# A change to a kernel

A Trainium2 kernel in raw Bass. Each change is traced through the code before it is run; then its result is given, and at the end why.

## The inputs

From the reference program:

~~~python
D_MODEL = 2048
BATCH = 1
SEQ = 256
DEPTH = 1
CONV_WIDTH = D_MODEL // 2
CONV_K = 3
HEAD_DIM = 128
ATTN_WIDTH = D_MODEL // 2
N_HEADS = ATTN_WIDTH // HEAD_DIM
D_FF = 4 * D_MODEL
BLOCK_Q = 128
EPS = 1e-6
SPLIT_SIZES = (CONV_WIDTH, CONV_WIDTH, CONV_WIDTH,
               ATTN_WIDTH, ATTN_WIDTH, ATTN_WIDTH,
               N_HEADS, D_MODEL, D_MODEL)
IN_COLS = sum(SPLIT_SIZES)
SPLIT_POINTS = tuple(int(v) for v in np.cumsum(SPLIT_SIZES)[:-1])
ATTN_WIDTH_2 = D_MODEL // 2
ATTN_HEAD_DIM = 128
N_ATTN_HEADS = ATTN_WIDTH_2 // ATTN_HEAD_DIM
SSM_WIDTH = D_MODEL - ATTN_WIDTH_2
SSM_HEAD_DIM = 64
N_SSM_HEADS = SSM_WIDTH // SSM_HEAD_DIM
N_SSM_GROUPS = 2
SSM_HEADS_PER_GROUP = N_SSM_HEADS // N_SSM_GROUPS
D_STATE = 128
SSM_CONV = 4
SSM_CHUNK = 256
SSM_CONV_CH = SSM_WIDTH + 2 * N_SSM_GROUPS * D_STATE
MOBA_BLOCK = 256
MOBA_TOPK = 3
MOBA_Q_CHUNK = 32
REL_BUCKETS = 32
REL_MAX_DIST = 128
FFN_DIM = 5632
FFN_CONV = 3
_drawn_inputs = setup_inputs
def setup_inputs(seed=0):
    out = dict(first_inputs(seed))
    for name, value in second_inputs(seed + 1).items():
        if name != "x":
            out[name + "_2"] = value
    return out
def setup_inputs(seed=0):
    import zlib
    import numpy as np
    out = dict(_drawn_inputs(seed))
    spreads = {}
    factors = {'g_mix': 2.786,
     'b_gate': 8.0,
     'g_mlp': 3.231,
     'g_final': 2.797,
     'b_ada_2': 3.964,
     'norm_mix_g_2': 3.108,
     'rel_bias_2': 3.818,
     'attn_norm_g_2': 5.19,
     'conv_ssm_b_2': 32.357,
     'd_skip_2': 196.433,
     'ssm_norm_g_2': 5.956,
     'norm_ffn_g_2': 3.938,
     'conv_ffn_b_2': 21.662}
    for name, (base, spread) in spreads.items():
        noise = np.random.default_rng([zlib.crc32(name.encode()), seed]).standard_normal(out[name].shape)
        drawn = base * np.exp(spread * noise) if base else spread * noise
        out[name] = __import__('jax').numpy.asarray(drawn.astype(out[name].dtype))
    for name, factor in factors.items():
        out[name] = (out[name] * factor).astype(out[name].dtype)
    return out
~~~

## The kernel

This version passes the check below. Parts that the changes do not touch are left out, as marked.

~~~python
from collections import namedtuple
from contextlib import ExitStack
import numpy as np
import concourse.bass as bass
from concourse import mybir
from concourse.alu_op_type import AluOpType as ALU
F32 = mybir.dt.float32
F32R = mybir.dt.float32r
ACT = mybir.ActivationFunctionType
AX_X = mybir.AxisListType.X
P = 128
T = 256
D = 2048
NC = D // P
# ... lines 15 to 33 left out
POOL_LOWS = 3
VEC_SIZES = [("g_mix", 16), ("g_mlp", 16), ("b_gate", 32), ("conv_w", 24), ("b_f", 8), ("g_final", 16),
# ... lines 36 to 46 left out
STREAM = [("gate", 16), ("conv_in", 16), ("conv_mul", 8), ("v", 8), ("qk", 16), ("gate2", 16), ("branch", 16), ("mix", 16),
          ("ff", FF_GROUPS * GROUP1), ("in2", 20), ("heads", 3 * N_HEADS), ("out2", 16),
          ("ffn", FFN_GROUPS * GROUP2)]
PAIR0, _n = {}, 0
for _name, _size in STREAM:
    PAIR0[_name] = _n
    _n += _size // 2
ADA0 = {"gate": 0, "conv_in": 10, "v": 26, "qk": 32, "mix": 48, "ff": 64}
# ... lines 55 to 57 left out
CHUNKS = {"h%d" % (_i + 1): NC * _i for _i in range(4)}
# ... lines 59 to 64 left out
def build(nc, t):
    with ExitStack() as ctx:
# ... lines 67 to 71 left out
        def sem(name):
            if name not in sems:
                sems[name] = ctx.enter_context(nc.semaphore(name.replace(".", "_")))
            return sems[name]
# ... lines 76 to 79 left out
        X = sb("X", [P, NC, T])
        H = sb("H", [P, NC, 2 * T], F32R)
# ... lines 82 to 116 left out
        def V(name, i=0, n=1):
            return vec[:, bass.ds(VEC_AT[name] + i, n)]
# ... lines 119 to 125 left out
        conv = [work(6), work(7)]
# ... lines 127 to 156 left out
        def xb(i, n=1):
            return flat(X[:, bass.ds(i, n), :])
# ... lines 159 to 161 left out
        def piece(sp, pair, s, tiles, tile_pair, first=False):
            if not first:
                sp.wait_ge(sem("w_split"), 4 * pair + s + 1)
            cols = tiles.shape[2]
            lo, up = (0, PIECE) if s % 2 == 0 else (PIECE, cols)
            if cols < 2 * PIECE:
                cut = (cols // P + 1) // 2 * P
                lo, up = (0, cut) if s % 2 == 0 else (cut, cols)
            src = tiles[bass.ds(2 * tile_pair + s // 2, 1), :, lo:up].rearrange("a p c -> (a p) c")
            sp.dma_start(w_raw[:, s, 0:up - lo], src).then_inc(sem("w_landed%d" % s), 16)
        def stream(sp, pair0, pairs, tiles, tile_pair0):
            with sp.Fori(0, pairs) as i:
                for s in range(4):
                    piece(sp, pair0 + i, s, tiles, tile_pair0 + i)
        def cast_high0(act, A, slot):
            act.wait_ge(sem("w_landed%d" % slot), 16)
            A(w_hi[:, slot, :], w_raw[:, slot, :], ACT.Copy).then_inc(sem("w_high"), 1)
        def load_c_row(engine, n):
            engine.dma_start(c_rows[n], bass.AP(t["c_row"].tensor, n * ADA_K, [[0, P], [1, ADA_K]]))\
                .then_inc(sem("c_landed"), 16)
        def ssm_y(dve, STT, j):
            dve.wait_ge(sem("ssm.out"), 2 * j + 2)
            STT(zb(2 * j), zb(2 * j), V("d_skip", j), bank[5][:, 0:256], ALU.mult, ALU.add)\
                .then_inc(sem("ssm.y"), 1)
# ... lines 186 to 195 stand in the diff
            load_c_row(sp, 0)
            sp.dma_start(wf_raw[:, :, :], t["w_f"]).then_inc(sem("wf_landed"), 16)
            sp.dma_start(con[:, :], t["consts"]).then_inc(sem("con_landed"), 16)
            sp.dma_start(wdt_raw[:, :, :], t["w_dt"]).then_inc(sem("wdt_landed"), 16)
            sp.dma_start(rel[0:REL_BUCKETS, :], t["rel_bias"]).then_inc(sem("con_landed"), 16)
            stream(sp, PAIR0["gate"] + 1, 7, t["w_gate"], 1)
            stream(sp, PAIR0["conv_in"], PAIR0["gate2"] - PAIR0["conv_in"], t["w_z"], 0)
            stream(sp, PAIR0["gate2"], 8, t["w_gate"], 8)
            stream(sp, PAIR0["branch"], 8, t["w_branch"], 0)
            stream(sp, PAIR0["mix"], 8, t["w_mix"], 0)
            sp.wait_ge(sem("branch.operand"), 8 + N_HEADS)
            sp.dma_start(relhot, t["rel_onehot"]).then_inc(sem("hot_landed"), 16)
            with sp.Fori(0, FF_GROUPS) as g:
                stream(sp, PAIR0["ff"] + 16 * g, 8, t["w_ff1"], 8 * g)
                stream(sp, PAIR0["ff"] + 16 * g + 8, 8, t["w_ff2"], 8 * g)
            stream(sp, PAIR0["in2"], PAIR0["out2"] - PAIR0["in2"], t["w_in2"], 0)
            stream(sp, PAIR0["out2"], 8, t["w_out2"], 0)
            with sp.Fori(0, FFN_GROUPS) as g:
                stream(sp, PAIR0["ffn"] + 19 * g, 11, t["w_up"], 11 * g)
                stream(sp, PAIR0["ffn"] + 19 * g + 11, 8, t["w_down"], 8 * g)
            for n, (m, size) in enumerate(OUT_PARTS):
                sp.wait_ge(sem("final.out"), n + 1)
                sp.dma_start(t["out"][:, m:m + size, :], Z[:, m:m + size, :]).then_inc(sem("out_stored"), 16)
            sp.wait_ge(sem("out_stored"), 16 * len(OUT_PARTS))
        @block.tensor
        def _(pe):
            def mm(out, lhsT, rhs, start, stop):
                return nc.tensor.matmul(out, lhsT, rhs, start=start, stop=stop, skip_group_check=True)
            def keep_warm(n):
                for _ in range(n):
                    mm(bank[5][:, :], wn[:, 0:P], wn[:, :], True, True)
            def unit(pair, par, buf, chunks, operand=None, operand_base=0, two_banks=False, between=None, fresh=False):
                cut = FIRST_CHUNKS if chunks == NC else (chunks + 1) // 2
                pe.wait_ge(sem("bank_read"), 2 * (pair - fresh) + par + 1)
                for h, (k0, n) in enumerate(((0, cut), (cut, chunks - cut))):
                    if h and between:
                        between()
                    pe.wait_ge(sem("w_split"), CREDIT + 4 * pair + 2 * par + h + 1)
                    dst = bank[2 * h + par] if two_banks else bank[par]
                    def high(c):
                        start = c == 0 and (h == 0 or two_banks)
                        return mm(dst[:, :], w_hi[:, 2 * par + h, c * P:(c + 1) * P], buf[:, k0 + c, :], start, False)
                    def low(c):
# ... lines 239 to 245 stand in the diff
                            end = low(c)
                        else:
                            low(c)
                            end = high(c)
                    end.then_inc(sem("piece_used"), 1)
            def pair_of_units(pair, *args, **kwargs):
                for par in range(2):
                    unit(pair, par, *args, **kwargs)
            def joined_unit(pair, buf, chunks):
                cut = FIRST_CHUNKS if chunks == NC else (chunks + 1) // 2
                pe.wait_ge(sem("bank_read"), 2 * pair + 2)
                for k in range(chunks):
                    h, c = (0, k) if k < cut else (1, k - cut)
                    if c == 0:
                        pe.wait_ge(sem("w_split"), CREDIT + 4 * pair + 2 + h + 1)
                    high, low = (w[:, 2 + h, c * P:(c + 1) * P] for w in (w_hi, w_lo))
# ... lines 262 to 266 left out
            def token_sums(squares, weight, first=False, done=False):
                for b in range(2):
                    last = mm(bank[4][:, b:b + 1], squares[:, b * P:(b + 1) * P], weight, first and b == 0, done)
                if done:
                    last.then_inc(sem("norm.summed"), 1)
            def spread(name):
                pe.wait_ge(sem("norm.inverse"), NTH[name])
                mm(spread_out, ones[:, :], R[:, :], True, True).then_inc(sem("norm.spread"), 1)
            def pair_high_first(pair, operand_base, pool_base):
                for par in range(2):
                    pe.wait_ge(sem("bank_read"), 2 * pair + par + 1)
                out = bank[2:4]
                for k in range(NC):
                    h, lhs = k // FIRST_CHUNKS, slice(k % FIRST_CHUNKS * P, (k % FIRST_CHUNKS + 1) * P)
                    if k % FIRST_CHUNKS == 0:
                        pe.wait_ge(sem("w_split"), CREDIT + 4 * pair + h + 3)
                    pe.wait_ge(sem("h_high"), operand_base + k + 1)
                    for par in range(2):
                        mm(out[par][:, 0:T], w_hi[:, 2 * par + h, lhs], H[:, k, 0:T], k == 0, False)
                        mm(out[par][:, T:2 * T], w_lo[:, 2 * par + h, lhs], H[:, k, 0:T], False, False)
                first = list(range(2 * POOL_LOWS))
# ... lines 288 to 294 stand in the diff
                        end = mm(out[par][:, T:2 * T], w_hi[:, 2 * par + h, lhs], H[:, k, T:2 * T], False, k == NC - 1)
                        if k == NC - 1:
                            end.then_inc(sem("piece_used"), 2 - par)
                        elif k == FIRST_CHUNKS - 1 and par == 0:
                            end.then_inc(sem("piece_used"), 1)
            def sum_squares(name):
                pe.wait_ge(sem("norm.squares"), NTH[name])
                if NTH[name] > 1 and name != "ng1":
                    pe.wait_ge(sem("norm.root"), NTH[name] - 1)
# ... lines 304 to 310 stand in the diff
            for b in range(2):
                last = mm(bank[6][:, b:b + 1], ss[:, b * P:(b + 1) * P], ones[:, 0:1], b == 0, True)
            last.then_inc(sem("n1.tok"), 1)
            with pe.Fori(2, 8) as i:
                pair_of_units(PAIR0["gate"] + i, H, NC)
            def narrow(w, rows, nth):
                pe.wait_ge(sem("wn_split"), nth)
                for k in range(NC):
                    last = mm(bank[5][0:rows, :], w[:, k, :], H[:, k, :], k == 0, k == NC - 1)
                last.then_inc(sem("soft.rows"), 1)
            def turn_narrow(heads, nth):
                pe.wait_ge(sem("soft.copied"), nth)
                pe.wait_ge(sem("sel_ready"), 2)
                sel = small[0:2 * heads, SEL_AT[heads]:SEL_AT[heads] + heads]
                for b in range(2):
                    out = bank[4][:, b * heads:(b + 1) * heads]
                    mm(out, narrow_rows[0:2 * heads, b * P:(b + 1) * P], sel, b == 0, False)
# ... lines 328 to 330 left out
            pair_of_units(PAIR0["conv_in"], H, NC)
            turn_narrow(8, 1)
            with pe.Fori(1, 8) as i:
                pair_of_units(PAIR0["conv_in"] + i, H, NC)
# ... lines 335 to 339 left out
            with pe.Fori(0, 8) as i:
                pair_of_units(PAIR0["conv_mul"] + i, H, NC)
            with pe.Fori(0, 7) as i:
                pair_of_units(PAIR0["qk"] + i, H, NC)
            def attention(name, tl, k_step, k0, v0, fill, out_sem, out0, ahead):
                def scores(h):
# ... lines 346 to 349 left out
                    q, k = tl.qs[h % 2], zb(k0 + k_step * h)
# ... lines 351 to 383 left out
            attention("at1", at1, 2, 17, 32, lambda h, par: unit(PAIR0["gate2"] + h, par, H, NC), "branch.operand", 8,
                      ahead=lambda: pair_of_units(PAIR0["qk"] + 7, H, NC))
            pair_of_units(PAIR0["branch"], B, NC, "branch.operand", two_banks=True)
            with pe.Fori(1, 8) as i:
                pair_of_units(PAIR0["branch"] + i, B, NC, two_banks=True)
            with pe.Fori(0, 8) as i:
                pair_of_units(PAIR0["mix"] + i, U, NC, "merged")
            unit(PAIR0["ff"], 0, H, NC, "h_ready", CHUNKS["h2"])
            sum_squares("n2")
            unit(PAIR0["ff"], 1, H, NC)
            def ff1(g, first=0):
                with pe.Fori(first, 8) as i:
                    pair_of_units(PAIR0["ff"] + 16 * g + i, H, NC)
            def ff2(g, pairs=8):
                with pe.Fori(0, pairs) as i:
                    pair_of_units(PAIR0["ff"] + 16 * g + 8 + i, U, NC, "ff.u_ready", 16 * g)
# ... lines 400 to 409 left out
            token_sums(ss, epsb[:, 0:1], first=True)
# ... lines 411 to 413 left out
            token_sums(conv[1], ones[:, 0:1], done=True)
# ... lines 415 to 441 left out
            pair_high_first(PAIR0["in2"], CHUNKS["h3"], 0)
            pair_of_units(PAIR0["in2"] + 1, H, NC, fresh=True)
            with pe.Fori(2, 6) as i:
                pair_of_units(PAIR0["in2"] + i, H, NC)
            narrow(wdt, 32, 2)
            pair_of_units(PAIR0["in2"] + 6, H, NC)
            turn_narrow(16, 2)
            pair_of_units(PAIR0["in2"] + 7, H, NC)
            pair_of_units(PAIR0["in2"] + 8, H, NC)
# ... lines 451 to 453 left out
            pair_of_units(PAIR0["in2"] + 9, H, NC)
# ... lines 455 to 496 left out
            def outputs(h):
# ... lines 498 to 501 left out
                elif h % 2 == 0:
# ... lines 503 to 508 left out
            def head_slot(i):
# ... lines 510 to 513 left out
                elif what == 0 and i:
                    between = lambda: turn(h - 1)
                unit(PAIR0["heads"] + i // 2, i % 2, H, NC, between=between)
# ... lines 517 to 527 left out
            def half_unit(pair, slot, half, first=0, end=FIRST_CHUNKS):
                if first == 0:
                    pe.wait_ge(sem("w_split"), CREDIT + 4 * pair + slot + 1)
                for c in range(first, end):
                    k = 8 * half + c
                    if slot == 0:
                        pe.wait_ge(sem("out2.operand"), k + 1)
# ... lines 535 to 553 left out
            token_sums(ss, ones[:, 0:1], first=True)
# ... lines 555 to 566 left out
            with pe.Fori(2, 7) as i:
                pair_of_units(PAIR0["out2"] + i, B, NC)
            def last_pair(name, pair, buf, chunks):
# ... lines 570 to 572 left out
                token_sums(ss, ones[:, 0:1], first=True)
# ... lines 574 to 608 left out
            def ffn_group(g, first=0, down_pairs=8):
                pair = PAIR0["ffn"] + 19 * g
                with pe.Fori(first, FFN_BLOCKS) as i:
                    pair_of_units(pair + i, H, NC)
                first_down(pair + FFN_BLOCKS, FFN_BLOCKS * g)
                with pe.Fori(1, down_pairs) as i:
                    pair_of_units(pair + FFN_BLOCKS + i, U, FFN_BLOCKS)
            pair_high_first(PAIR0["ffn"], CHUNKS["h4"], POOL_LOWS)
            pair_of_units(PAIR0["ffn"] + 1, H, NC, fresh=True)
# ... lines 618 to 624 left out
        def _(act):
# ... lines 626 to 633 left out
            def load_sigmoid():
                A(small[:, 16:17], V("g_mix"), ACT.Sigmoid)
# ... lines 636 to 639 left out
            def take_half(pair, par, scale=1.0, slot=None, other=False):
                used = 2 * par + 2 if slot is None else slot + 1
                act.wait_ge(sem("piece_used"), CREDIT + 4 * pair + used)
                src = bank[par + 2 * other if slot is None else slot]
                A(half[par], src[:, T:2 * T], ACT.Copy, scale=scale).then_inc(sem("halves"), 1)
            def root(name, count=D, eps=0):
                src = bank[bank_of_sum[name]] if name in bank_of_sum else bank[4]
                act.wait_ge(sem("norm.summed"), NTH[name])
                if NTH[name] > 1 and name != "ng1":
                    act.wait_ge(sem("norm.inverse"), NTH[name] - 1)
                out, sums = (token_root, bank[4][:, 0:2]) if name in BY_TOKEN else (src[:, T:2 * T], src[:, 0:T])
                A(out, sums, ACT.Sqrt, bias=epsb[:, eps:eps + 1], scale=1.0 / count).then_inc(sem("norm.root"), 1)
            act.wait_ge(sem("ones_ready"), 1)
            load_sqrt()
            act.wait_ge(sem("gain_landed"), 16)
            def first_chunks(i):
# ... lines 656 to 665 stand in the diff
                A(zb(4 * i, 4), xb(4 * i, 4), ACT.Square).then_inc(sem("x_squares"), 1)
            def c_sigmoid(n):
                act.wait_ge(sem("c_landed"), 16 * n + 16)
                A(c_sigs[n], c_rows[n], ACT.Sigmoid).then_inc(sem("c_sig"), 1)
            def plain(pair, par, chunk=None, ahead=True, cast_ahead=False, scale=1.0):
                if cast_ahead:
                    cast_high(pair + 1, par, 0)
                take_half(pair, par, scale, other=cast_ahead)
                if not cast_ahead:
                    cast_high(pair + 1, par, 0)
                cast_high(pair + 1, par, 1)
                if chunk is not None and ahead:
                    load_ada(chunk + 2, par)
            for par in range(2):
                plain(PAIR0["gate"], par)
                square(2 * par)
                square(2 * par + 1)
            for par in range(2):
                plain(PAIR0["gate"] + 1, par)
# ... lines 685 to 689 left out
            load_ada(ADA0["gate"], 0)
            load_ada(ADA0["gate"] + 1, 1)
# ... lines 692 to 694 left out
            for par in range(2):
                plain(PAIR0["gate"] + 2, par)
            with act.Fori(0, 5) as i:
                for par in range(2):
                    plain(PAIR0["gate"] + 3 + i, par, ADA0["gate"] + 2 * i + par)
# ... lines 700 to 718 left out
            with act.Fori(0, 4) as i:
                for par in range(2):
                    plain(PAIR0["conv_mul"] + i, par)
                    act.wait_ge(sem("conv_mul.y"), 2 * i + par + 1)
                    act.sem_inc(sem("wait_over"), 1)
# ... lines 724 to 787 left out
            with act.Fori(0, 8) as i:
                for par in range(2):
                    pair, m = PAIR0["branch"] + i, 2 * i + par
                    act.wait_ge(sem("branch.gated"), 2 * m + 2)
                    A(sig[par], flat(G[:, bass.ds(m, 1), 0, :]), ACT.Sigmoid, bias=V("b_gate", m)).then_inc(sem("gates_open"), 1)
                    A(wide[par], flat(G[:, bass.ds(m, 1), 1, :]), ACT.Sigmoid, bias=V("b_gate", 16 + m)).then_inc(sem("gates_open"), 1)
# ... lines 794 to 799 left out
                    act.sem_inc(sem("wait_over"), 1)
                    A(ob(U, m, 0), conv[par], ACT.Copy).then_inc(sem("merged_high"), 1)
            c_sigmoid(1)
            with act.Fori(0, 8) as i:
                for par in range(2):
# ... lines 805 to 809 left out
                    A(ob(H, m, 0), xb(m), ACT.Copy, scale=V("g_mlp", m)).then_inc(sem("h_high"), 1)
# ... lines 811 to 813 left out
            def ff1_unit(pair, par, m, u, chunk):
# ... lines 815 to 818 left out
                A(conv[par], wide[par], ACT.Square).then_inc(sem("ff.u_full"), 1)
                cast_high(pair + 1, par, 1)
                load_ada(chunk + 2, par)
            def ff2_unit(pair, par, m, block, chunk, squares=False):
# ... lines 823 to 825 left out
                if squares:
                    act.wait_ge(sem("ff.x"), m + 1)
                    A(wide[par], xb(block), ACT.Square).then_inc(sem("ff.squared"), 1)
                    A(conv[par], xb(block), ACT.Square, scale=V("g_final", block)).then_inc(sem("ff.squared_g"), 1)
                if chunk is not None:
                    load_ada(chunk + 2, par)
            def ff2_last():
                cast_high(PAIR0["in2"], 1, 0)
                act.sem_inc(sem("halves"), 1)
# ... lines 835 to 851 left out
            for k in range(NC):
                act.wait_ge(sem("normed"), k + 1)
                A(H[:, k, 0:T], zb(16 + k), ACT.Identity, bias=mod[:, k:k + 1]).then_inc(sem("h_high"), 1)
            root("n3b")
            def conv_sigmoid(m, par):
                act.wait_ge(sem("in2_conv.conv"), m + 1)
                A(sig[par], conv[par], ACT.Sigmoid).then_inc(sem("in2_conv.sig"), 1)
# ... lines 859 to 866 left out
            def soft_steps():
                A(small[:, 480:496], V("a_log", 0, 16), ACT.Exp).then_inc(sem("a_exp"), 1)
# ... lines 869 to 901 left out
            def take_out(h):
# ... lines 903 to 906 left out
                A(attn_out[:, h, :], bank[7][:, 0:256], ACT.Copy, scale=V("g_attn", h)).then_inc(sem("at2.out"), 1)
# ... lines 908 to 917 left out
            def ssm_high(k):
                act.wait_ge(sem("ssm.normed"), k + 1)
                A(ob(B, k, 0), work(4 + k % 4), ACT.Copy).then_inc(sem("out2.high"), 1)
            def head_slot(i):
# ... lines 922 to 924 left out
                elif what == 0 and i:
# ... lines 926 to 942 left out
            def attn_high(h):
                act.wait_ge(sem("attn.normed"), h + 1)
# ... lines 945 to 958 left out
            def gained(block):
                A(zb(block), xb(block), ACT.Copy, scale=V("g_out", block)).then_inc(sem("down.gained"), 1)
            def last_squares(name, units):
                act.sem_inc(sem("halves"), 1)
                act.wait_ge(sem(name + ".x"), units)
                A(wide[1], xb(NC - 1), ACT.Square).then_inc(sem(name + ".squared"), 1)
            def gated_unit(name, pair, par, m, block, gate, squares, ahead=True, first=False, slot=None):
                if first:
                    cast_high(pair + 1, par, 0)
                take_half(pair, par, mod[:, bass.ds(gate + block, 1)], slot)
# ... lines 969 to 971 left out
                if ahead and not first:
# ... lines 973 to 990 left out
            for k in range(NC):
                act.wait_ge(sem("normed"), NC + k + 1)
                A(H[:, k, 0:T], zb(16 + k), ACT.Identity, bias=mod[:, 48 + k:49 + k]).then_inc(sem("h_high"), 1)
            def ffn_group(g, final, first=False):
                pair = PAIR0["ffn"] + 19 * g
                load_sigmoid()
                def up(i, cast_ahead=False, other=False):
# ... lines 998 to 1003 left out
                    act.wait_ge(sem("up.conv"), 2 * FFN_BLOCKS * g + 2 * i + 1)
                    A(sig[0], conv[0], ACT.Sigmoid).then_inc(sem("up.sig"), 1)
# ... lines 1006 to 1010 left out
                up(0, cast_ahead=True, other=first)
# ... lines 1012 to 1016 left out
                for par in range(2):
                    gated_unit("down", pair, par, 16 * g + par, par, 80, final, first=True)
# ... lines 1019 to 1023 left out
            ffn_group(0, False, first=True)
# ... lines 1025 to 1031 left out
        def _(dve):
# ... lines 1033 to 1039 left out
            def split_low(pair, par, h):
                slot = 2 * par + h
                dve.wait_ge(sem("w_high"), 4 * pair + slot + 1)
                TT(w_lo[:, slot, :], w_raw[:, slot, :], w_hi[:, slot, :].bitcast(F32), ALU.subtract)\
# ... lines 1044 to 1064 left out
                dve.wait_ge(sem("norm.inverse"), NTH[name])
            def inverse_by_token(name):
                dve.wait_ge(sem("norm.root"), NTH[name])
                link(v.reciprocal(token_inverse, token_root))
                TT(R[:, :].rearrange("p (b t) -> p b t", b=2), ident.unsqueeze(1).to_broadcast([P, 2, P]),
                   token_inverse.unsqueeze(2).to_broadcast([P, 2, P]), ALU.mult).then_inc(sem("norm.inverse"), 1)
                dve.wait_ge(sem("norm.spread"), 1 + BY_TOKEN.index(name))
            v.memset(epsb[:, 0:1], EPS)
            v.memset(epsb[:, 1:2], EPS * EPS)
            v.memset(rel[REL_BUCKETS:REL_BUCKETS + 1, :], 1.0).then_inc(sem("rel_ones"), 1)
            v.memset(ones[:, :], 1.0).then_inc(sem("ones_ready"), 1)
            dve.sem_inc(sem("w_split"), CREDIT)
            dve.sem_inc(sem("piece_used"), CREDIT)
            dve.sem_inc(sem("bank_read"), 2)
            dve.sem_inc(sem("ada_acc"), 1)
            dve.sem_inc(sem("ada_credit"), 1)
            dve.wait_ge(sem("gain_landed"), 16)
# ... lines 1082 to 1094 stand in the diff
                if chunk is not None:
                    add_ada(chunk, 0, par)
                n = add_halves(pair, par, total[par])
                split_low(pair + 1, par, 0)
                dve.wait_ge(sem("bank_read"), n)
                TT(out, total[par], scale, ALU.mult).then_inc(sem(name + ".out"), 1)
                split_low(pair + 1, par, 1)
            def raw_unit(pair, par):
                add_halves(PAIR0["gate"] + pair, par, flat(G[:, pair:pair + 1, par, :]))
                split_low(PAIR0["gate"] + pair + 1, par, 0)
                split_low(PAIR0["gate"] + pair + 1, par, 1)
            def add_squares(n, size, other):
                dve.wait_ge(sem("x_squares"), n)
                link(TT(zb(0, size), zb(0, size), zb(other, size), ALU.add))
            raw_unit(0, 0)
            add_squares(2, 4, 4)
# ... lines 1111 to 1119 left out
            plain_normed("gate", PAIR0["gate"] + 2, 0, flat(G[:, 2:3, 0, :]))
            dve.wait_ge(sem("bank_read"), 2 + 2 * PAIR0["gate"] + 4)
            first_gates = G[:, 0:2, :, :].rearrange("p a b t -> p (a b) t")
            TT(first_gates, first_gates, R[:, :].unsqueeze(1).to_broadcast([P, 4, T]), ALU.mult)\
                .then_inc(sem("gate.out"), 4)
            link(TT(R_squared, R[:, :], R[:, :], ALU.mult))
            plain_normed("gate", PAIR0["gate"] + 2, 1, flat(G[:, 2:3, 1, :]))
            dve.wait_ge(sem("gate.out"), 6)
# ... lines 1128 to 1130 left out
            TT(wf[:, :, 8:16], wf_raw, wf[:, :, 0:8].bitcast(F32), ALU.subtract).then_inc(sem("wn_split"), 1)
            silu_row(0)
            with dve.Fori(0, 5) as i:
                for par in range(2):
                    plain_normed("gate", PAIR0["gate"] + 3 + i, par, flat(G[:, bass.ds(i + 3, 1), par, :]),
                                 ADA0["gate"] + 2 * i + par)
# ... lines 1137 to 1148 left out
            TT(wdt[:, :, 16:32], wdt_raw, wdt[:, :, 0:16].bitcast(F32), ALU.subtract).then_inc(sem("wn_split"), 1)
# ... lines 1150 to 1152 left out
            for b in range(2):
                s = slice(8 * b, 8 * b + 8)
                link(STT(y[:, s], bank[4][:, s], small[:, 2 + b:3 + b], V("b_f", 0, 8), ALU.mult, ALU.add))
# ... lines 1156 to 1159 left out
            STT(logf, y, 0.0, l, ALU.min, ALU.subtract).then_inc(sem("f.logs"), 1)
# ... lines 1161 to 1163 left out
            with dve.Fori(0, 4) as i:
                for par in range(2):
# ... lines 1166 to 1172 left out
                    TS(conv[par], u, V("conv_w", 16 + m), None, ALU.mult).then_inc(sem("tap"), 1)
                    dve.wait_ge(sem("tap"), 3 * m + 1)
                    STT(conv[par][:, 1:T], u[:, 0:T - 1], V("conv_w", 8 + m), conv[par][:, 1:T], ALU.mult, ALU.add)\
                        .then_inc(sem("tap"), 1)
                    dve.wait_ge(sem("tap"), 3 * m + 2)
                    STT(conv[par][:, 2:T], u[:, 0:T - 2], V("conv_w", m), conv[par][:, 2:T], ALU.mult, ALU.add)\
                        .then_inc(sem("tap"), 1)
                    dve.wait_ge(sem("tap"), 3 * m + 3)
                    TT(wide[par], conv[par], zb(2 * m), ALU.mult).then_inc(sem("conv_mul.y"), 1)
                    split_low(pair + 1, par, 1)
                    dve.wait_ge(sem("conv_mul.high"), m + 1)
                    TT(ob(B, m, 1), wide[par], ob(B, m, 0).bitcast(F32), ALU.subtract).then_inc(sem("branch.operand"), 1)
# ... lines 1185 to 1194 left out
            def attention(name, tl, fill, out_sem):
# ... lines 1196 to 1213 left out
                def finish(h):
                    dve.wait_ge(sem(name + ".high"), h + 1)
                    TT(ob(B, 8 + h, 1), bank[7][:, 0:256], ob(B, 8 + h, 0).bitcast(F32), ALU.subtract)\
# ... lines 1217 to 1229 left out
            attention("at1", at1, lambda h, par: plain_normed(
                "gate", PAIR0["gate2"] + h, par, flat(G[:, 8 + h:9 + h, par, :]), total=gate_total), "branch.operand")
            dve.sem_inc(sem("branch.gated"), 4)
            with dve.Fori(0, 8) as i:
                for par in range(2):
# ... lines 1235 to 1237 left out
                    TT(conv[par], bank[2 + par][:, 0:T], half2[par], ALU.add).then_inc(sem("bank_read"), 1)
# ... lines 1239 to 1241 left out
                    dve.wait_ge(sem("bank_read"), 2 + 2 * pair + par + 1)
                    TT(total[par], total[par], sig[par], ALU.mult).then_inc(sem("branch.gated"), 1)
                    TT(conv[par], conv[par], wide[par], ALU.mult).then_inc(sem("branch.gated"), 1)
                    dve.wait_ge(sem("branch.gated"), 4 + 2 * m + 2)
                    TT(conv[par], total[par], conv[par], ALU.add).then_inc(sem("merge"), 1)
                    split_low(pair + 1, par, 1)
                    dve.wait_ge(sem("merged_high"), m + 1)
                    TT(ob(U, m, 1), conv[par], ob(U, m, 0).bitcast(F32), ALU.subtract).then_inc(sem("merged"), 1)
            after_branch[0] = True
            def clear_ss(name):
                if name == "ff":
                    v.memset(ssg, 0.0).then_inc(sem("ff.ssg"), 1)
                v.memset(ss[:, :], 0.0).then_inc(sem(name + ".ss"), 1)
            def add_square(name, par, local):
                dve.wait_ge(sem(name + ".squared"), local + 1)
                dve.wait_ge(sem(name + ".ss"), local + 1)
# ... lines 1258 to 1263 stand in the diff
                    add_ada(ADA0["mix"] + m, 0, par)
                    n = add_halves(pair, par, total[par])
                    dve.wait_ge(sem("bank_read"), n)
                    TT(xb(m), xb(m), total[par], ALU.add).then_inc(sem("mix.x"), 1)
                    split_low(pair + 1, par, 0)
                    split_low(pair + 1, par, 1)
                    dve.wait_ge(sem("h_high"), CHUNKS["h2"] + m + 1)
                    dve.wait_ge(sem("mix.x"), m + 1)
                    STT(ob(H, m, 1), xb(m), V("g_mlp", m), ob(H, m, 0).bitcast(F32), ALU.mult, ALU.subtract)\
                        .then_inc(sem("h_ready"), 1)
                    add_square("mix", par, m)
            dve.wait_ge(sem("mix.ss"), 1 + NC)
            dve.sem_inc(sem("norm.squares"), 1)
            inverse("n2")
            def ff_group(g, final):
                pair = PAIR0["ff"] + 16 * g
                with dve.Fori(0, 8) as i:
                    for par in range(2):
# ... lines 1282 to 1289 left out
                        TT(ob(U, u, 1), conv[par], ob(U, u, 0).bitcast(F32), ALU.subtract).then_inc(sem("ff.u_ready"), 1)
# ... lines 1291 to 1293 left out
                def second(i, par):
# ... lines 1295 to 1305 left out
                    if final:
# ... lines 1307 to 1309 left out
                        TT(ssg, ssg, conv[par], ALU.add).then_inc(sem("ff.ssg"), 1)
# ... lines 1311 to 1315 left out
            def modulation(first, end):
                cols = slice(first, end)
                link(TT(mod[:, cols], ada_sum[:, cols], ada_sum[:, ADA_BLOCKS + first:ADA_BLOCKS + end], ALU.add))
                link(TT(mod[:, cols], mod[:, cols], V("b_ada", first, end - first), ALU.add))
            for g in range(FF_GROUPS):
                if g == FF_GROUPS - 1:
                    dve.wait_ge(sem("ada_acc"), 1 + ADA0["ff"] + 32 * g)
                    modulation(0, 48)
                    STT(small[:, 24:25], V("g_final", NC - 1), V("g_final", NC - 1), epsb[:, 0:1], ALU.mult, ALU.add)
                    link(STT(g1[:, :], mod[:, 16:32], 1.0, V("g_mix2", 0, 16), ALU.add, ALU.mult))
                    link(TT(g1[:, :], g1[:, :], V("g_final", 0, 16), ALU.mult))
# ... lines 1327 to 1333 left out
            STT(conv[1], xb(NC - 1), small[:, 24:25], xb(NC - 1), ALU.mult, ALU.mult).then_inc(sem("ff.squared_g"), 1)
            dve.sem_inc(sem("bank_read"), 1)
            dve.sem_inc(sem("norm.squares"), 2)
            def modulated(gain, shift, chunks, normed, pair):
                for k in range(NC):
                    STT(zb(16 + k), xb(k), gain[:, k:k + 1], spread_out, ALU.mult, ALU.mult).then_inc(sem("normed"), 1)
                    if k == 3:
                        split_low(pair, 1, 1)
                dve.sem_inc(sem("h_ready"), POOL_LOWS)
                for k in range(POOL_LOWS, NC):
                    dve.wait_ge(sem("h_high"), chunks + k + 1)
                    dve.wait_ge(sem("normed"), normed + k + 1)
                    STT(H[:, k, T:2 * T], zb(16 + k), mod[:, shift + k:shift + k + 1], H[:, k, 0:T].bitcast(F32),
                        ALU.add, ALU.subtract).then_inc(sem("h_ready"), 1)
            inverse_by_token("n3")
            modulated(g1, 0, CHUNKS["h3"], 0, PAIR0["in2"])
# ... lines 1350 to 1363 left out
            def conv_unit(pair, par, m, out, split_ahead=False):
# ... lines 1365 to 1367 left out
                TS(conv[par], u, V("ssm_w", 36 + m), V("ssm_b", m), ALU.mult, ALU.add).then_inc(sem("tap"), 1)
                for d in range(1, 4):
                    dve.wait_ge(sem("tap"), TAPS["in2_conv"] + 3 * m + d)
                    step = STT(conv[par][:, d:T], u[:, 0:T - d], V("ssm_w", 36 - 12 * d + m), conv[par][:, d:T],
                               ALU.mult, ALU.add)
                    step.then_inc(sem("tap" if d < 3 else "in2_conv.conv"), 1)
                split_low(pair + 1, par, 1)
                dve.wait_ge(sem("in2_conv.sig"), m + 1)
                dve.wait_ge(sem("in2_conv.conv"), m + 1)
                TT(out, conv[par], sig[par], ALU.mult).then_inc(sem("in2_conv.out"), 1)
            def channels_and_gate(i, split_ahead=False):
# ... lines 1379 to 1382 left out
                dve.sem_inc(sem("in2.z_raw"), 1)
# ... lines 1384 to 1397 left out
            link(STT(g2[:, :], mod[:, 64:80], 1.0, V("g_ffn", 0, 16), ALU.add, ALU.mult))
# ... lines 1399 to 1405 left out
            for b in range(2):
                s = slice(16 * b, 16 * b + 16)
                link(TT(y[:, s], bank[4][:, s], V("dt_bias", 0, 16), ALU.add))
# ... lines 1409 to 1465 left out
            def ssm_normed(k):
                if k >= 4:
                    dve.wait_ge(sem("out2.operand"), k - 3)
                STT(work(4 + k % 4), zb(2 * k), V("g_ssm", k), R_group[k // 4], ALU.mult, ALU.mult)\
                    .then_inc(sem("ssm.normed"), 1)
            def ssm_low(k):
                dve.wait_ge(sem("out2.high"), k + 1)
                TT(ob(B, k, 1), work(4 + k % 4), ob(B, k, 0).bitcast(F32), ALU.subtract).then_inc(sem("out2.operand"), 1)
            def head_slot(i):
# ... lines 1475 to 1482 left out
                if i < NC:
                    STT(xb(i), xb(i), V("g_final", i), R2, ALU.mult, ALU.mult).then_inc(sem("n3.x"), 1)
# ... lines 1485 to 1490 left out
                dve.sem_inc(sem("at2.qkv"), 1)
# ... lines 1492 to 1510 left out
            def attn_normed(h, n):
                TT(attn_out[:, h:h + n, :], attn_out[:, h:h + n, :], spread_out.unsqueeze(1).to_broadcast([P, n, T]), ALU.mult)\
                    .then_inc(sem("attn.normed"), n)
            def attn_low(h, n):
                dve.wait_ge(sem("out2.high"), 8 + h + n)
                TT(B[:, 8 + h:8 + h + n, T:2 * T], attn_out[:, h:h + n, :], B[:, 8 + h:8 + h + n, 0:T].bitcast(F32), ALU.subtract)\
                    .then_inc(sem("out2.operand"), n)
# ... lines 1518 to 1532 left out
            def gated(name, pair, par, m, block, gate, squares, ahead=True, first=False, slot=None):
                if first:
# ... lines 1535 to 1538 left out
                STT(total[par], src[:, 0:T], mod[:, bass.ds(gate + block, 1)], half[par], ALU.mult, ALU.add)\
                    .then_inc(sem("bank_read"), 1)
                if ahead and not squares and not first:
# ... lines 1542 to 1547 left out
                if ahead and squares and not first:
# ... lines 1549 to 1553 left out
            def gated_last(name, pair, gate, units):
                joined_result(pair)
                STT(xb(NC - 1), bank[1][:, 0:T], mod[:, gate + NC - 1:gate + NC], xb(NC - 1), ALU.mult, ALU.add)\
                    .then_inc(sem(name + ".x"), 1)
                dve.wait_ge(sem(name + ".x"), units)
                dve.sem_inc(sem("bank_read"), 1)
# ... lines 1560 to 1570 left out
            modulated(g2, 48, CHUNKS["h4"], NC, PAIR0["ffn"])
            def ffn_conv(pair, par, m, n):
                dve.wait_ge(sem("bank_read"), n)
                u = total[par]
                TS(conv[par], u, V("ffn_w", 176 + m), V("ffn_b", m), ALU.mult, ALU.add).then_inc(sem("tap"), 1)
                dve.wait_ge(sem("tap"), TAPS["up"] + 2 * m + 1)
                STT(conv[par][:, 1:T], u[:, 0:T - 1], V("ffn_w", 88 + m), conv[par][:, 1:T], ALU.mult, ALU.add)\
                    .then_inc(sem("tap"), 1)
                dve.wait_ge(sem("tap"), TAPS["up"] + 2 * m + 2)
                STT(conv[par][:, 2:T], u[:, 0:T - 2], V("ffn_w", m), conv[par][:, 2:T], ALU.mult, ALU.add)\
                    .then_inc(sem("up.conv"), 1)
            def ffn_group(g, final, first=False):
                pair = PAIR0["ffn"] + 19 * g
                def up(i, split_ahead=False, other=False):
# ... lines 1585 to 1594 left out
                    TT(wide[1], conv[0], sig[0], ALU.mult).then_inc(sem("up.silu"), 1)
# ... lines 1596 to 1599 left out
                    dve.wait_ge(sem("up.conv"), m + 2)
                    TT(wide[0], wide[1], conv[1], ALU.mult).then_inc(sem("up.act"), 1)
                    dve.wait_ge(sem("u_high"), FF_GROUPS * FF_BLOCKS + j + 1)
                    TT(ob(U, i, 1), wide[0], ob(U, i, 0).bitcast(F32), ALU.subtract).then_inc(sem("ffn.u_ready"), 1)
                    split_low(pair + i + 1, 1, 1)
                up(0, split_ahead=True, other=first)
# ... lines 1606 to 1610 left out
                for par in range(2):
                    gated("down", pair, par, 16 * g + par, par, 80, final, first=True)
# ... lines 1613 to 1617 left out
            ffn_group(0, False, first=True)
            with dve.Fori(1, FFN_GROUPS - 1) as g:
                ffn_group(g, False)
            ffn_group(FFN_GROUPS - 1, True)
            gated_last("down", PAIR0["ffn"] + 19 * FFN_GROUPS - 1, 80, FFN_GROUPS * NC)
            inverse_by_token("n5")
            dve.wait_ge(sem("down.gained"), NC)
            for m, size in OUT_PARTS:
                TT(Z[:, m:m + size, :], Z[:, m:m + size, :], spread_out.unsqueeze(1).to_broadcast([P, size, T]), ALU.mult)\
                    .then_inc(sem("final.out"), 1)
        @block.gpsimd
        def _(pool):
            def gate_row(h):
                if h == 1:
                    pool.wait_ge(sem("ada_acc"), 1 + ADA0["qk"] + 16)
                if h >= 2:
                    pool.wait_ge(sem("at1.biased"), h - 1)
                row = bass.AP(t["gate_rows"].tensor, h * 384, [[0, P], [1, 384]])
                pool.dma_start(key_bias[h % 2], row).then_inc(sem("row_landed%d" % (h % 2)), 16)
# ... lines 1637 to 1642 stand in the diff
            pool.wait_ge(sem("rows_stored"), 16)
            for h in range(N_HEADS):
                gate_row(h)
                mask_row(h)
            def modulated_low(shift, chunks, normed):
                for k in range(POOL_LOWS):
                    pool.wait_ge(sem("normed"), normed + k + 1)
# ... lines 1650 to 1656 stand in the diff
            pool.wait_ge(sem("relrow_ready"), 1)
            pool.dma_start(t["rel_rows"], relrow.unsqueeze(1).to_broadcast([N_HEADS, 23, REL_W])).then_inc(sem("rows_stored"), 16)
            pool.wait_ge(sem("rows_stored"), 32)
            def bias_rows(h):
                if h >= 2:
                    pool.wait_ge(sem("at2.biased"), 2 * h - 2)
                rows = bass.AP(t["rel_rows"].tensor, h * 23 * REL_W + 127, [[REL_W - 16, 8], [REL_W - 1, 16], [1, 256]])
                pool.dma_start(relb[h % 2], rows).then_inc(sem("relb_landed%d" % (h % 2)), 16)
            def decay_row(h):
                if h >= 2:
                    pool.wait_ge(sem("ssm.exp"), h - 1)
                row = bass.AP(t["dec_rows"].tensor, h * 384, [[0, P], [1, 384]])
                pool.dma_start(at2.dec[h % 2], row).then_inc(sem("row_landed%d" % (h % 2)), 16)
            def decay_exponents(h):
                pool.wait_ge(sem("row_landed%d" % (h % 2)), 16 * (N_HEADS // 2 + h // 2 + 1))
                before, behind, later = (dec_cols[:, n, h:h + 1] for n in range(3))
                tile = at2.dec[h % 2]
                nc.gpsimd.tensor_scalar(tile[:, 0:128], tile[:, 0:128], before, 0.0, ALU.subtract, ALU.min)
                nc.gpsimd.tensor_scalar(tile[:, 128:256], tile[:, 128:256], behind, 0.0, ALU.add, ALU.min)
                nc.gpsimd.tensor_scalar(tile[:, 256:384], tile[:, 256:384], later, 0.0, ALU.subtract, ALU.min)\
# ... lines 1677 to 1693 left out
            modulated_low(48, CHUNKS["h4"], NC)
# ... lines 1695 to 1712 left out
    on = dist >= 0
# ... lines 1714 to 1723 left out
def layout(a):
# ... lines 1725 to 1735 left out
    vectors = {
        "g_mix": columns(a["g_mix"]), "g_mlp": columns(a["g_mlp"]), "b_gate": columns(a["b_gate"]),
# ... lines 1738 to 1748 left out
    arrays = {
# ... lines 1750 to 1754 left out
        "w_gate": gates,
# ... lines 1756 to 1790 left out
~~~

## The check

Each version is built for the chip and then run in the instruction-level simulator with its race detector on. The run must end, and the outputs must be finite and agree with the reference within bounds. A version can fail by a data race, a semaphore race, a deadlock, NaN or inf, wrong values, a read of memory that it has not written, or a refusal by the build. The simulator fills memory that was never written with NaN and refuses most reads of bytes that still belong to an earlier tile.

## Change 1, to the kernel above

~~~diff
--- before.py
+++ after.py
@@ -186,10 +186,11 @@
         @block.sync
         def _(sp):
             sp.dma_start(vec[:, 0:NC], t["vectors"][:, 0:NC]).then_inc(sem("gain_landed"), 16)
+            piece(sp, 0, 0, t["w_gate"], 0, first=True)
             for i in range(4):
                 sp.dma_start(X[:, 4 * i:4 * i + 4, :], t["x"][:, 4 * i:4 * i + 4, :]).then_inc(sem("x_landed%d" % i), 16)
-                if i < 2:
-                    piece(sp, 0, i, t["w_gate"], 0, first=True)
+                if i == 1:
+                    piece(sp, 0, 1, t["w_gate"], 0, first=True)
             for s in (2, 3):
                 piece(sp, 0, s, t["w_gate"], 0, first=True)
             sp.dma_start(vec[:, NC:VEC_N], t["vectors"][:, NC:VEC_N]).then_inc(sem("vec_landed"), 16)
@@ -239,7 +240,12 @@
                         stop = c == n - 1 and (h == 1 or two_banks)
                         return mm(dst[:, T:2 * T], w_lo[:, 2 * par + h, c * P:(c + 1) * P], buf[:, k0 + c, 0:T], False, stop)
                     for c in range(n):
-                        if par == 0 and operand and c % 2 == 0:
+                        if par == 0 and operand == "first" and c % 2 == 0:
+                            i = (k0 + c) // 4
+                            pe.wait_ge(sem("h_ready"), 3 * i + (3 if c % 4 == 2 else 2))
+                            if c % 4 == 2:
+                                pe.wait_ge(sem("pool_low"), i + 1)
+                        elif par == 0 and operand and c % 2 == 0:
                             pe.wait_ge(sem(operand), operand_base + k0 + min(c + 2, n))
                         if c % 2 == 0:
                             high(c)
@@ -288,7 +294,7 @@
                 for k in first[POOL_LOWS:] + first[:POOL_LOWS] + list(range(2 * POOL_LOWS, NC)):
                     h, lhs = k // FIRST_CHUNKS, slice(k % FIRST_CHUNKS * P, (k % FIRST_CHUNKS + 1) * P)
                     if k < POOL_LOWS:
-                        pe.wait_ge(sem("pool_low"), pool_base + k + 1)
+                        pe.wait_ge(sem("pool_low"), 4 + pool_base + k + 1)
                     else:
                         pe.wait_ge(sem("h_ready"), operand_base + k + 1)
                     for par in range(2):
@@ -304,7 +310,7 @@
                 out = bank[bank_of_sum[name]] if name in bank_of_sum else bank[4]
                 squares = {"ng0": ss_group[0], "ng1": ss_group[1]}[name] if name in ("ng0", "ng1") else ss[:, :]
                 mm(out[:, 0:T], ones[:, :], squares, True, True).then_inc(sem("norm.summed"), 1)
-            pair_of_units(PAIR0["gate"], H, NC, "h_ready", CHUNKS["h1"])
+            pair_of_units(PAIR0["gate"], H, NC, "first")
             pair_of_units(PAIR0["gate"] + 1, H, NC)
             pe.wait_ge(sem("ones_ready"), 1)
             sum_squares("n1")
@@ -656,10 +662,11 @@
                 act.wait_ge(sem("x_landed%d" % i), 16)
                 for k in range(4 * i, 4 * i + 4):
                     A(H[:, k, 0:T], X[:, k, :], ACT.Copy, scale=V("g_mix", k)).then_inc(sem("h_high"), 1)
+            cast_high0(act, A, 0)
             for i in range(4):
                 first_chunks(i)
-                if i < 2:
-                    cast_high0(act, A, i)
+                if i == 1:
+                    cast_high0(act, A, 1)
             cast_high0(act, A, 2)
             cast_high0(act, A, 3)
             def square(i):
@@ -1082,13 +1089,14 @@
             def first_low(i):
                 dve.wait_ge(sem("w_high"), i + 1)
                 TT(w_lo[:, i, :], w_raw[:, i, :], w_hi[:, i, :].bitcast(F32), ALU.subtract).then_inc(sem("w_split"), 1)
+            first_low(0)
             for i in range(4):
-                for k in range(4 * i, 4 * i + 4):
+                for k in range(4 * i, 4 * i + 3):
                     dve.wait_ge(sem("h_high"), k + 1)
                     STT(H[:, k, T:2 * T], X[:, k, :], V("g_mix", k), H[:, k, 0:T].bitcast(F32), ALU.mult, ALU.subtract)\
                         .then_inc(sem("h_ready"), 1)
-                if i < 2:
-                    first_low(i)
+                if i == 1:
+                    first_low(1)
             first_low(2)
             first_low(3)
             def plain_normed(name, pair, par, out, chunk=None, total=total, scale=R[:, :]):
@@ -1258,6 +1266,7 @@
                 TT(ss[:, :], ss[:, :], wide[par], ALU.add).then_inc(sem(name + ".ss"), 1)
             silu_row(1)
             clear_ss("mix")
+            dve.sem_inc(sem("h_ready"), 4)
             with dve.Fori(0, 8) as i:
                 for par in range(2):
                     pair, m = PAIR0["mix"] + i, 2 * i + par
@@ -1637,6 +1646,15 @@
             def mask_row(h):
                 pool.wait_ge(sem("row_landed%d" % (h % 2)), 16 * (h // 2 + 1))
                 nc.gpsimd.tensor_tensor(key_bias[h % 2], key_bias[h % 2], MASK, ALU.add).then_inc(sem("at1.bias_ready"), 1)
+            pool.wait_ge(sem("gain_landed"), 16)
+            for i in range(4):
+                k = 4 * i + 3
+                pool.wait_ge(sem("x_landed%d" % i), 16)
+                nc.gpsimd.tensor_scalar(conv[i % 2], X[:, k, :], V("g_mix", k), None, ALU.mult).then_inc(sem("pool_link"), 1)
+                pool.wait_ge(sem("pool_link"), i + 1)
+                pool.wait_ge(sem("h_high"), k + 1)
+                nc.gpsimd.tensor_tensor(H[:, k, T:2 * T], conv[i % 2], H[:, k, 0:T].bitcast(F32), ALU.subtract)\
+                    .then_inc(sem("pool_low"), 1)
             pool.wait_ge(sem("con_landed"), 32)
             pool.wait_ge(sem("f.rows"), 1)
             pool.dma_start(t["gate_rows"], gate_rows).then_inc(sem("rows_stored"), 16)
@@ -1650,7 +1668,7 @@
                     pool.wait_ge(sem("h_high"), chunks + k + 1)
                     nc.gpsimd.tensor_scalar(zb(16 + k), zb(16 + k), mod[:, shift + k:shift + k + 1], None, ALU.add)\
                         .then_inc(sem("pool_link"), 1)
-                    pool.wait_ge(sem("pool_link"), normed // NC * POOL_LOWS + k + 1)
+                    pool.wait_ge(sem("pool_link"), 4 + normed // NC * POOL_LOWS + k + 1)
                     nc.gpsimd.tensor_tensor(H[:, k, T:2 * T], zb(16 + k), H[:, k, 0:T].bitcast(F32), ALU.subtract)\
                         .then_inc(sem("pool_low"), 1)
             modulated_low(0, CHUNKS["h3"], 0)
~~~

### Trace

1. The hunks in order.
 - SP: `piece(sp, 0, 0, ...)` now precedes all X loads. Piece 1 follows X load 1.
 - PE `unit`: a new `operand == "first"` case waits on `h_ready` and `pool_low`.
 - PE `pair_high_first`: the `pool_low` threshold rises by 4.
 - PE: the first gate pair passes `"first"` instead of `"h_ready", CHUNKS["h1"]`.
 - ACT: `cast_high0` of slot 0 moves before `first_chunks(0)`. Slot 1 stays after i=1.
 - DVE: `first_low(0)` moves to the front, and the low-half loop drops k=3,7,11,15.
 - DVE: `sem_inc(h_ready, 4)` before the mix loop.
 - Pool: four pairs of instructions form the low half of chunks 3,7,11,15 through `conv[0]`/`conv[1]`.
 - Pool: the `pool_link` threshold in `modulated_low` rises by 4.

2. Can the start-up order deadlock? SP issues gain, piece 0, X0, X1, piece 1, X2, X3, pieces 2 and 3. With `first=True` no piece waits on `w_split`. ACT waits `w_landed0`, casts (w_high=1), does chunks 0-3 and 4-7, then waits `w_landed1` and casts (w_high=2), then chunks 8-15 and slots 2 and 3. DVE `first_low(0)` waits w_high 1, its loop waits `h_high` 1,2,3, then 5,6,7, then `first_low(1)` waits w_high 2. ACT never waits for DVE or Pool in this stretch of printed lines. Every wait points to work issued ahead on another queue, so no cycle forms.

3. Are slots still matched with counts? `w_split` rises to CREDIT+1 for slot 0, +2 for slot 1, +3, +4. PE waits `CREDIT + 4*0 + 2*par + h + 1`, which is slot+1. The order of slots 0,1,2,3 is kept on SP, ACT and DVE alike.

4. PE waits by hand. DVE increments `h_ready` three times per group: chunk 4i gives 3i+1, 4i+1 gives 3i+2, 4i+2 gives 3i+3. Pool gives `pool_low` i+1 for chunk 4i+3.
 - k0=0, c=0: i=0, waits h_ready 2, covering chunks 0 and 1.
 - c=2: waits 3 and pool_low 1, covering chunks 2 and 3.
 - c=4: i=1, waits 5. c=6: waits 6 and pool_low 2.
 - Second half, with cut 8: k0=8, c=0: i=2, waits 8, chunks 8 and 9. Last, c=6: k=14, i=3, waits 12 and pool_low 4.
 The definition of `FIRST_CHUNKS` is left out, but `k = 8 * half + c` in `half_unit`, with `end=FIRST_CHUNKS`, agrees with 8. Odd c uses the wait made at the even c before it. par 1 follows on the same PE queue, so its reads come after those waits.

5. Do the later `h_ready` thresholds survive? DVE gives 12, then `dve.sem_inc(sem("h_ready"), 4)` makes 16 before the mix loop. There m=0 gives 17. The ff unit waits 16+0+2=18 for chunks 0 and 1, which is right. Then 32 after mix, `POOL_LOWS` makes 35, and chunk k=3 reaches 36 = 32+3+1. Could the bulk increment release an early wait? The largest first-phase wait is 12, met by the twelve real increments. PE passes it before `piece_used` of gate pair 0, which leads through ACT's `halves` to the DVE work far ahead of `sem_inc`. All increments come from DVE, so no different increment can meet one wait.

6. `pool_low` and `pool_link`: four early increments each, then three for h3, three for h4. In h3, k=0 waits pool_link 4+0+1=5; PE waits pool_low 4+0+0+1=5. In h4, `normed // NC * POOL_LOWS` is 3, so k=0 gives 8, and PE gives 4+3+0+1=8. Both agree.

7. Pool arithmetic. For i=0, k=3: `tensor_scalar(conv[0], X[:,3,:], V("g_mix",3), None, mult)` after `gain_landed` and `x_landed0`; `vec[:,0:NC]` includes column 3. Then pool_link 1 is awaited, so the product is complete. Then `h_high` 4 covers `H[:,3,0:T]`, and the subtract writes `H[:,3,T:2T]`. This is the old multiply-then-subtract in two fp32 instructions. The operands are all SBUF, which GpSimd may use; the scalar form and the F32R destination have printed twins in `modulated_low`. DVE writes other chunks, so no bytes are shared there.

8. Is `conv[0]` overwritten at i=2 while the i=0 subtract still reads it? No line waits for pool_low on Pool. Before i=2, however, Pool waited `pool_link >= 2`, the completion of the i=1 multiply, which was issued after the i=0 subtract. The Trainium skill's GPSIMD page says each core works its share of the partitions and takes N+1 once it has finished its share of N, and completion needs all eight cores. Each core touches its own partitions of conv, so completion of the i=1 multiply entails that the i=0 subtract is done. The same holds for conv[1] at i=3.

9. Does another engine hold `conv` then? `conv = [work(6), work(7)]`. The printed gate phase uses `total`, half buffers, zb and G, not conv. The next printed writer is `TS(conv[par], ...)` in conv_mul. It lies behind gate pair 0: Pool's subtract raises pool_low, PE waits 4, `piece_used`, ACT `halves`, DVE. That orders it. Whether `c_rows[0]`, `wf_raw` or another early landing place shares work(6) or work(7) is decided in lines left out; nothing printed shows it.

10. Later overwrites: X is updated in mix and H high halves are rewritten by ACT with h2. Both come after PE used chunk 15, hence after Pool's last read of X and of the high half. No new hazard there. Pool's first later wait, `con_landed` 32, comes after four short pairs that wait only for SP, ACT and Pool's own `pool_link`.

11. Weighing: no printed line gives a fault. The counts close at 12+4 and at 4+3+3, and every new read has its producer awaited. The riskiest new access is the Pool write to `conv[i % 2]`: its reuse is closed by `pool.wait_ge(sem("pool_link"), i + 1)` of the preceding trip, and only a hidden alias of work(6)/work(7) remains. The forecast is a pass.

Verdict before the run: it passes the check (chance of passing: 82 in 100).

### Result

The version passed the check. It also gave the right result on a Trainium2 chip.

## Why change 1 passed

A near version failed with a semaphore race:

~~~text
SemaphoreRace: DVE (I-9068) increments semaphore 120:h_ready from 12 to 16 and is not ordered after PE (I-654)'s wait for it >= 2, which can be met by DVE (I-9043) (incremented it to 1), DVE (I-9045) (incremented it to 2) and also by this update: on hardware the wait may pass after either.
~~~

From that version to this one:

~~~diff
--- before.py
+++ after.py
@@ -1098,5 +1098,4 @@
                 if i == 1:
                     first_low(1)
-            dve.sem_inc(sem("h_ready"), 4)
             first_low(2)
             first_low(3)
@@ -1268,4 +1267,5 @@
             silu_row(1)
             clear_ss("mix")
+            dve.sem_inc(sem("h_ready"), 4)
             with dve.Fori(0, 8) as i:
                 for par in range(2):
~~~

The easiest place to break is the `h_ready` count. DVE now forms twelve low halves instead of sixteen, so `dve.sem_inc(sem("h_ready"), 4)` must restore the base of 16 used by later thresholds. The "first" waits run from 2 to 12.

Placed right after the low-half loop, the +4 was reported: it raises `h_ready` "from 12 to 16 and is not ordered after PE (I-654)'s wait for it >= 2". Being on the same engine as the real increments did not help. The PSUM page of the Trainium skill says a sequencer instruction waits only for earlier instructions to be dispatched, so its increment is no completion signal. The message adds that the wait "may pass after either".

In this version the +4 stands after `clear_ss("mix")`. Printed lines order it after every early wait. PE's last par 0 matmul raises `piece_used` after the wait for 12. ACT's `take_half` waits CREDIT + 2 on that, and then issues `square`, which raises `x_squares`. DVE waits for 2 of these in `add_squares(2, 4, 4)`, long before the mix loop. Unit par 1 has no `h_ready` wait. The +4 still precedes the mix increments, so 16 + 2 = 18 is right for the ff unit.

The trace in hindsight. Step 5 decided it: it asked whether the bulk increment could release an early wait and closed it with the order through `piece_used`. One sentence there is false: "All increments come from DVE, so no different increment can meet one wait." The near run shows DVE's own +4 able to meet PE's wait for 2; only the ordering protects it. The `halves` link in that step rests on `add_halves`, whose body is left out; `x_squares` gives a printed chain. Recounted, the thresholds 2, 3, 5, 6, 8, 12 and the bases 16, 32, 35, 36, 5 and 8 hold. Step 9 left an alias of `work(6)`/`work(7)` open; the simulator pass shows no race there in that run.

To carry over. When a bulk `sem_inc` replaces increments that moved to another engine, check that it is ordered after every earlier wait it could satisfy, or after the increments which that wait counted, even when the same engine makes the other increments.
